# A change to a kernel

A Trainium2 kernel in Tile for eight cores. Each change is traced through the code before it is run; then its result is given, and at the end why.

## The inputs

From the reference program:

~~~python
D_MODEL = 1024
BATCH = 1
SEQ = 512
DEPTH = 1
CHUNK = 64
N_HEADS = 8
HEAD_DIM = 64
D_ATTN = N_HEADS * HEAD_DIM
LEFT_CHUNKS = 8
BAND = (LEFT_CHUNKS + 1) * CHUNK
REL_CLIP = 128
N_REL = 2 * REL_CLIP + 1
D_CONV = D_MODEL // 2
CONV_W = 31
N_BRANCH = 2
D_IN = 2 * D_CONV + 3 * D_ATTN + N_BRANCH * D_MODEL
PEER_HEADS = 8
PEER_NKEYS = 128
PEER_N = PEER_NKEYS * PEER_NKEYS
PEER_DQ = 256
PEER_DH = PEER_DQ // 2
PEER_TOPK = 16
PEER_BLOCK = 128
EPS = 1e-6
NEG_INF = -1e30
kernel_name = 'hybrid_conv_chunkattn_peer_adaln'
_drawn_inputs = setup_float32
def setup_float32(seed: int = 0) -> dict:
    key = jax.random.key(0)
    ks = jax.random.split(key, 24)
    f32 = jnp.float32
    def nrm(k, shape, scale):
        return jax.random.normal(k, shape, f32) * scale
    L, D = DEPTH, D_MODEL
    return {
        'x': nrm(ks[0], (BATCH, SEQ, D), 1.0),
        'c': nrm(ks[1], (BATCH, D), 1.0),
        'w_ada': nrm(ks[2], (L, D, 6 * D), 0.5 * D ** -0.5),
        'b_ada': nrm(ks[3], (L, 6 * D), 0.02),
        'norm1_g': 1.0 + nrm(ks[4], (L, D), 0.1),
        'norm2_g': 1.0 + nrm(ks[5], (L, D), 0.1),
        'w_in': nrm(ks[6], (L, D, D_IN), D ** -0.5),
        'conv_dw': nrm(ks[7], (L, CONV_W, D_CONV), CONV_W ** -0.5),
        'conv_b': nrm(ks[8], (L, D_CONV), 0.02),
        'conv_ln_g': 1.0 + nrm(ks[9], (L, D_CONV), 0.1),
        'conv_ln_b': nrm(ks[10], (L, D_CONV), 0.02),
        'w_conv_out': nrm(ks[11], (L, D_CONV, D), D_CONV ** -0.5),
        'q_norm_g': 1.0 + nrm(ks[12], (L, HEAD_DIM), 0.1),
        'k_norm_g': 1.0 + nrm(ks[13], (L, HEAD_DIM), 0.1),
        'rel_bias': nrm(ks[14], (L, N_HEADS, N_REL), 0.5),
        'w_attn_out': nrm(ks[15], (L, D_ATTN, D), D_ATTN ** -0.5),
        'w_out': nrm(ks[16], (L, D, D), D ** -0.5),
        'peer_wq': nrm(ks[17], (L, D, PEER_HEADS * PEER_DQ), D ** -0.5),
        'peer_keys': nrm(ks[18], (L, PEER_HEADS, 2, PEER_NKEYS, PEER_DH), PEER_DH ** -0.5),
        'peer_u': nrm(ks[19], (L, PEER_N, D), D ** -0.5),
        'peer_v': nrm(ks[20], (L, PEER_N, D), PEER_HEADS ** -0.5),
    }
def setup_float32(seed=0):
    import zlib
    import numpy as np
    out = dict(_drawn_inputs(seed))
    spreads = {}
    factors = {'b_ada': 4.096,
     'norm1_g': 4.14,
     'norm2_g': 2.697,
     'conv_b': 8.0,
     'conv_ln_g': 4.216,
     'conv_ln_b': 23.077,
     'q_norm_g': 8.0,
     'k_norm_g': 8.0,
     'rel_bias': 4.995}
    for name, (base, spread) in spreads.items():
        noise = np.random.default_rng([zlib.crc32(name.encode()), seed]).standard_normal(out[name].shape)
        drawn = base * np.exp(spread * noise) if base else spread * noise
        out[name] = __import__('jax').numpy.asarray(drawn.astype(out[name].dtype))
    for name, factor in factors.items():
        out[name] = (out[name] * factor).astype(out[name].dtype)
    return out
def setup_inputs():
    return {k: jnp.asarray(v).astype(jnp.bfloat16) for k, v in setup_float32(0).items()}
~~~

## The kernel

This version passes the check below. Parts that the changes do not touch are left out, as marked.

~~~python
from concourse import mybir
import concourse.bass as bass
from concourse.masks import make_identity
BF = mybir.dt.bfloat16
F32 = mybir.dt.float32
U32 = mybir.dt.uint32
ALU = mybir.AluOpType
AF = mybir.ActivationFunctionType
AX = mybir.AxisListType
EN = mybir.EngineType
GROUPS = [list(range(8))]
EPS = 1e-6
# ... lines 13 to 20 left out
def kernel(tc, ins, outs):
    nc = tc.nc
    V, S, T, P, Q = nc.vector, nc.scalar, nc.tensor, nc.gpsimd, nc.sync
    pid = nc.sync.partition_id()
    def exchange(dst, src, **kw):
        red = "reduce" in kw
        with tc.collective(replica_groups=GROUPS, shared_outs=[dst], shared_ins=[src] if red else [], sems=1) as cc:
            (r,) = cc.sems
            inc = cc.remote_dma_broadcast_einops(dst, src, remote_sem=r, **kw)
            cc.wait_inc(r, inc, acquire=[dst], acquire_for_writing=[src] if red else [])
    x, w_in = ins["x"], ins["w_in"]
    with tc.sbuf_pool(name="const", bufs=1) as cst, tc.sbuf_pool(name="big", bufs=1) as big, \
            tc.psum_pool(name="ps", bufs=8) as psp, tc.tile_pool(name="dr", bufs=1, space=bass.MemoryType.DRAM) as drp, \
            tc.manual_schedule(engines={EN.PE, EN.Activation, EN.DVE, EN.SP, EN.Pool}):
        def bank(dt=F32):
            return psp.tile([128, 512] if dt == F32 else [128, 1024], dt, tag="b", name="b")
        wa = big.tile([128, 16384], BF, tag="r1", name="xa")
        xt = wa[:, 6144:10240].rearrange("p (t n) -> p t n", t=4)
        wab = wa[:, 10240:12288].rearrange("p (b n) -> p b n", b=8)
        wqkv = wa[:, 12288:13824].rearrange("p (b n) -> p b n", b=8)
        wgt = wa[:, 13824:15872].rearrange("p (b n) -> p b n", b=8)
        wad = wa[:, 0:6144].rearrange("p (b n) -> p b n", b=8)
        ust = big.tile([128, 16, 1024], BF, tag="r2", name="ust")
        wy = big.tile([128, 16, 1024], BF, tag="wv", name="wy")
        wco, wao, wot = wy[:, 0:4, :], wy[:, 4:8, :], wy[:, 8:16, :]
        wqh = cst.tile([128, 8, 256], BF, name="wqh")
        keyT = cst.tile([128, 2, 128], BF, name="keyT")
        fr = tc.sbuf_pool(name="front", bufs=1)
        frp = fr.__enter__()
        ccol = frp.tile([128, 8], BF, name="ccol")
        S.dma_start(out=ccol[:], in_=ins["c"][0, :].rearrange("(p b) -> p b", b=8))
        brows = frp.tile([72, 128], BF, name="brows")
        rows_of = lambda n: ins[n][0, :].rearrange("(b p) -> b p", p=128)
# ... lines 54 to 70 stand in the diff
            wcol(wqkv[:, :, 64 * j:64 * j + 64], 1024 + 512 * j, 64)
        qkg = frp.tile([128, 2, 64], BF, name="qkg")
        for j, n in enumerate(("q_norm_g", "k_norm_g")):
            P.dma_start(out=qkg[:, j, :], in_=ins[n][0:1, :].to_broadcast([128, 64]))
        P.dma_start(out=brows[56:64, :], in_=rows_of("norm2_g"))
        P.dma_start(out=brows[64:68, :], in_=rows_of("conv_ln_g"))
        P.dma_start(out=brows[68:72, :], in_=rows_of("conv_ln_b"))
        cbrow = frp.tile([1, 64], BF, name="cbrow")
        xo = frp.tile([64, 1024], BF, name="xo")
        kst = frp.tile([128, 2, 128], BF, name="kst")
        def loads_a():
            for j in range(4):
                wcol(wab[:, :, 64 * j:64 * j + 64], 512 * (j // 2), 64)
# ... lines 84 to 103 stand in the diff
        V.tensor_copy(out=identf[:], in_=ident[:])
        flip = cst.tile([128, 128], BF, name="flip")
        P.memset(flip[:], 0.0)
        P.affine_select(out=flip[:], in_=flip[:], compare_op=ALU.not_equal, fill=1.0, base=-127,
                        pattern=[[1, 128]], channel_multiplier=1)
        onesf = cst.tile([128, 128], F32, name="onesf")
        V.memset(onesf[:], 1.0)
        onesb = cst.tile([128, 128], BF, name="onesb")
        V.memset(onesb[:], 1.0)
        meanb = cst.tile([128, 128], BF, name="meanb")
        V.memset(meanb[:], 1.0 / 1024)
        epst = cst.tile([128, 1], F32, name="epst")
        V.memset(epst[:], EPS)
        mhalf = cst.tile([128, 1], F32, name="mhalf")
        V.memset(mhalf[:], -0.5)
        dmy = cst.tile([128, 1], F32, name="dmy")
        iom = cst.tile([128, 128, 16], BF, name="iom")
        P.iota(iom[:], pattern=[[1, 128], [0, 16]], base=0, channel_multiplier=0, allow_small_or_imprecise_dtypes=True)
        cf = frp.tile([128, 3, 8], F32, name="cf")
        chl = frp.tile([128, 8, 2], BF, name="chl")
        S.activation(out=cf[:, 0, :], in_=ccol[:], func=AF.Tanh, scale=0.5)
        S.activation(out=dmy[:], in_=epst[:], func=AF.Sqrt)
        V.scalar_tensor_tensor(out=cf[:, 1, :], in0=cf[:, 0, :], scalar=1.0, in1=ccol[:], op0=ALU.add, op1=ALU.mult)
        V.tensor_scalar(out=cf[:, 2, :], in0=cf[:, 1, :], scalar1=0.5, scalar2=None, op0=ALU.mult)
        V.tensor_copy(out=chl[:, :, 0], in_=cf[:, 2, :])
        V.tensor_tensor(out=chl[:, :, 1], in0=cf[:, 2, :], in1=chl[:, :, 0], op=ALU.subtract)
        frow = frp.tile([1, 640], BF, name="frow")
        V.tensor_copy(out=frow[:, 0:384], in_=rb[:, 256:257].to_broadcast([1, 384]))
        for k in range(2):
            pf = bank()
            pc = bank(BF)
            T.transpose(pc[:, 0:1], rb[:, 128 - 128 * k:256 - 128 * k], ident[0:1, 0:1])
            rc = frp.tile([128, 1], BF, name="rc%d" % k)
            V.tensor_copy(out=rc[:], in_=pc[:, 0:1])
            T.matmul(pf[0:1, 0:128], lhsT=rc[:], rhs=flip[:], start=True, stop=True)
            V.tensor_copy(out=frow[:, 384 + 128 * k:512 + 128 * k], in_=pf[0:1, 0:128])
        fdr = drp.tile([1, 640], BF, name="fdr")
        Q.dma_start(out=fdr[:], in_=frow[:])
        mb = frp.tile([128, 512], BF, name="mb")
        fap = fdr[:]
        Q.dma_start(out=mb[:], in_=bass.AP(fap.tensor, fap.offset, [[1, 128], [1, 512]]))
        f1 = tc.sbuf_pool(name="f1", bufs=1)
        f1p = f1.__enter__()
        ss = frp.tile([128, 4], F32, name="ss")
        rs = frp.tile([128, 3, 4], F32, name="rs")
        rh = frp.tile([128, 4], BF, name="rh")
        junk = f1p.tile([128, 1024], BF, tag="rsb", name="junk")
        dg = f1p.tile([128, 4, 2, 128], BF, tag="dg", name="dg")
        pm = bank()
        def rms(t0, t1):
            for t in range(t0, t1):
                S.activation(out=junk[:], in_=xt[:, t, :], func=AF.Square, accum_out=ss[:, t:t + 1])
            r = slice(t0, t1)
            S.activation(out=rs[:, 0, r], in_=ss[:, r], func=AF.Sqrt, scale=1.0 / 1024, bias=epst[:])
            V.reciprocal(out=rs[:, 0, r], in_=rs[:, 0, r])
            V.tensor_copy(out=rh[:, r], in_=rs[:, 0, r])
            V.tensor_copy(out=rs[:, 1, r], in_=rh[:, r])
            V.tensor_tensor(out=rs[:, 2, r], in0=rs[:, 0, r], in1=rs[:, 1, r], op=ALU.subtract)
            for t in range(t0, t1):
                for z in range(2):
                    V.tensor_scalar(out=dg[:, t, z, :], in0=ident[:], scalar1=rs[:, 1 + z, t:t + 1], scalar2=None, op0=ALU.mult)
        def modcols(h):
            for k in range(3 * h, 3 * h + 3):
                for b in range(8):
                    T.matmul(pm[:, 2 * k:2 * k + 2], lhsT=wad[:, b, 128 * k:128 * k + 128], rhs=chl[:, b, :], start=b == 0, stop=b == 7)
        xrs = []
        def scaled(b, r):
            if b == len(xrs):
                xrs.append(bank())
            for t in r:
                for z in range(2):
                    T.matmul(xrs[b][:, 128 * t:128 * t + 128], lhsT=xt[:, t, 128 * b:128 * b + 128], rhs=dg[:, t, z, :], start=z == 0, stop=z == 1)
        pt = bank(BF)
        T.transpose(pt[:, 0:16], cw[:].rearrange("a b c -> a (b c)"), ident[0:16, 0:16])
        wtap = frp.tile([128, 16], F32, name="wtap")
        V.tensor_scalar(out=wtap[:], in0=pt[:, 0:16], scalar1=0.5, scalar2=None, op0=ALU.mult)
        id2 = frp.tile([128, 64], BF, name="id2")
        P.tensor_tensor(out=id2[:], in0=ident[:, 0:64], in1=ident[:, 64:128], op=ALU.add)
        dtap = frp.tile([128, 16, 64], BF, name="dtap")
        P.tensor_tensor(out=dtap[:], in0=id2[:].unsqueeze(1).to_broadcast([128, 16, 64]),
                        in1=wtap[:].unsqueeze(2).to_broadcast([128, 16, 64]), op=ALU.mult)
# ... lines 185 to 189 left out
        mc = frp.tile([128, 6], F32, name="mc")
        V.tensor_reduce(out=mc[:], in_=pm[:, 0:12].rearrange("p (k z) -> p k z", z=2), axis=AX.X, op=ALU.add)
        modx = cst.tile([128, 8, 6], F32, name="modx")
        exchange(modx[:], mc[:], repeat="R p f -> S p R f")
        V.tensor_copy(out=wab[0:1, 0, 0:1], in_=mc[0:1, 0:1])
        loads_a()
        rms(3, 4)
        pt = bank(BF)
        T.transpose(pt[:, 0:72], brows[:], ident[0:72, 0:72])
        bc = cst.tile([128, 72], F32, name="bc")
        V.tensor_copy(out=bc[:], in_=pt[:, 0:72])
        for b in range(4):
            scaled(b, range(3, 4))
        mod = cst.tile([128, 48], F32, name="mod")
        V.tensor_tensor(out=mod[:], in0=modx[:].rearrange("p r f -> p (r f)"), in1=bc[:, 0:48], op=ALU.add)
        a1 = cst.tile([128, 8], F32, name="a1")
        V.scalar_tensor_tensor(out=a1[:], in0=mod[:, 8:16], scalar=1.0, in1=bc[:, 48:56], op0=ALU.add, op1=ALU.mult)
        hh = f1p.tile([128, 8, 512], BF, name="hh")
        with tc.sbuf_pool(name="hp", bufs=5) as hp:
            h32s = []
            copier = [V.tensor_copy, V.tensor_copy, P.tensor_copy, S.copy, V.tensor_copy, P.tensor_copy, S.copy, V.tensor_copy]
            def wide(b):
                h32 = hp.tile([128, 512], F32, name="h32")
                S.activation(out=h32[:], in_=xrs[b][:], func=AF.Identity, scale=a1[:, b:b + 1], bias=mod[:, b:b + 1])
                h32s.append(h32)
            def low(b):
                for t in range(4):
                    T.matmul(pq[t][:, 0:128], lhsT=hls[b][:, 128 * t:128 * t + 128], rhs=wqkv[:, b, 0:128], start=False, stop=b == 7)
            hls = []
            for b in range(4):
                wide(b)
            pq = [bank() for _ in range(4)]
            copier[0](out=hh[:, 0, :], in_=h32s[0][:])
            for b in range(8):
                if b < 7:
                    copier[b + 1](out=hh[:, b + 1, :], in_=h32s[b + 1][:])
                hl = hp.tile([128, 512], BF, name="hl")
                hls.append(hl)
                V.tensor_tensor(out=hl[:], in0=h32s[b][:], in1=hh[:, b, :], op=ALU.subtract)
                for t in range(4):
                    T.matmul(pq[t][:, 0:192], lhsT=hh[:, b, 128 * t:128 * t + 128], rhs=wqkv[:, b, :], start=b == 0, stop=False)
                if b + 4 < 8:
                    scaled(b + 4, range(4))
                    wide(b + 4)
                if b > 0:
                    low(b - 1)
# ... lines 236 to 243 stand in the diff
        f2 = tc.sbuf_pool(name="f2", bufs=1, reuse_waits="tile")
        f2p = f2.__enter__()
        pab = [bank() for _ in range(2)]
# ... lines 247 to 262 stand in the diff
        tb = f1p.tile([128, 512], F32, tag="dg", name="tb")
        tb1 = f2p.tile([64, 512], F32, name="tb1")
        ta = f2p.tile([64, 512], F32, name="ta")
# ... lines 266 to 283 stand in the diff
            pg = bank()
            for b in range(8):
                T.matmul(pg[:], lhsT=wgt[:, b, 128 * j:128 * j + 128], rhs=hh[:, b, :], start=b == 0, stop=b == 7)
# ... lines 287 to 301 stand in the diff
            for e in engines:
                i = next(ublk)
                pu = bank(BF)
                for b in range(8):
                    T.transpose(pu[:, 128 * b:128 * b + 128], ust[:, i, 128 * b:128 * b + 128], ident[:])
                (V.tensor_copy if e == "v" else S.copy)(out=ut[:, :, i, :], in_=pu[:].rearrange("p (b e) -> p b e", b=8))
        gr = frp.tile([128, 8, 2, 64], BF, name="gr")
        send = frp.tile([128, 2, 4, 64], BF, name="send")
        recv = frp.tile([64, 2, 8, 64], BF, name="recv")
        pr = wa[:, 0:2048].rearrange("p (t n) -> p t n", t=4)
        st = f2p.tile([128, 4, 3], F32, name="st")
        pcv = bank()
        def conv(t):
            for p in range(16):
# ... lines 316 to 357 stand in the diff
            T.transpose(pt[:, 64 * b:64 * b + 64], xo[:, 128 * b:128 * b + 128], ident[0:64, 0:64])
        S.copy(out=xoT[:], in_=pt[:, 0:512].rearrange("p (b l) -> p b l", b=8))
        V.scalar_tensor_tensor(out=a2[:], in0=mod[:, 32:40], scalar=1.0, in1=bc[:, 56:64], op0=ALU.add, op1=ALU.mult)
        V.tensor_scalar(out=ga1[:], in0=mod[:, 16:24], scalar1=0.5, scalar2=None, op0=ALU.mult)
        utr("s")
        bns = f2p.tile([64, 6], F32, name="bns")
        mv = f2p.tile([64, 4], F32, name="mv")
        rc_, ra_ = recv[:, 1].rearrange("p r c -> p (r c)"), recv[:, 0].rearrange("p r c -> p (r c)")
        V.bn_stats(out=bns[:], in_=rc_)
# ... lines 367 to 373 stand in the diff
        for j in range(4):
            T.transpose(pz[:, 64 * j:64 * j + 64], zc[:, 128 * j:128 * j + 128], ident[0:64, 0:64])
        lnb = lambda z: bc[:, 64 + 4 * z:68 + 4 * z].unsqueeze(2).to_broadcast([128, 4, 64])
        tz = f2p.tile([128, 4, 64], F32, name="tz")
        vz = f2p.tile([128, 4, 64], F32, name="vz")
# ... lines 379 to 398 stand in the diff
        m1 = f2p.tile([128, 8, 64], F32, name="m1")
        m2 = f2p.tile([128, 8, 64], F32, name="m2")
        mg = f2p.tile([128, 8, 64], BF, name="mg")
        v8 = lambda t: t[:, 0:512].rearrange("p (d l) -> p d l", d=8)
# ... lines 403 to 431 stand in the diff
        V.tensor_copy(out=keyT[:], in_=pk[:, 0:256].rearrange("p (a b) -> p a b", a=2))
# ... lines 433 to 453 stand in the diff
                ps = bank()
                for t in (2 * g, 2 * g + 1):
                    for z in range(2):
                        c = 256 * (t % 2) + 128 * z
                        T.matmul(ps[:, c:c + 128], lhsT=qT[:, z, 128 * t:128 * t + 128], rhs=keyT[:, z, :], start=True, stop=True)
                psc.append(ps)
            r2t = big.tile([128, 2, 8192], BF, tag="r2", name="r2t")
            A = r2t[:, 0].rearrange("p (i t) -> p i t", i=16)
            oh = r2t[:, 1].rearrange("p (a z n k) -> p a z n k", a=2, z=2, n=128)
            xw = big.tile([128, 2, 4, 8, 16, 16], BF, tag="r1", name="xw")
# ... lines 464 to 470 stand in the diff
            dsm = ex.tile([128, 16, 16], BF, name="dsm")
            pos, last = 0, 0
            for a0, na, nb in rows:
                for q in range(na):
                    P.memset(stm[:, a0 + q, :], float(pos + nb * q))
# ... lines 476 to 501 stand in the diff
                sv = lp.tile([128, m, 16], F32, name="sv")
                si = lp.tile([128, m, 16], U32, name="si")
                ws_ = [lp.tile([128, 128], F32, name="wk%d" % j, bufs=1) for j in range(m)]
                src = lambda j: psc[tiles[j // 2] // 2][:, 256 * (tiles[j // 2] % 2) + 128 * (j % 2):][:, 0:128]
                for j in range(m):
                    V.max(out=sv[:, j, 0:8], in_=src(j))
                for j in range(m):
                    V.match_replace(out=ws_[j][:], in_to_replace=sv[:, j, 0:8], in_values=src(j), imm_value=NEG)
                for j in range(m):
                    V.max(out=sv[:, j, 8:16], in_=ws_[j][:])
                for j in range(m):
                    V.max_index(out=si[:, j, 0:8], in_max=sv[:, j, 0:8], in_values=src(j))
                for j in range(m):
                    V.max_index(out=si[:, j, 8:16], in_max=sv[:, j, 8:16], in_values=ws_[j][:])
                sv4 = sv[:].rearrange("p (h z) a -> p h z a", z=2)
                cand = lp.tile([128, nt, 50], F32, name="cand")
                pos = 0
                for a0, na, nb in rows:
                    n = na * nb
                    V.tensor_tensor(out=cand[:, :, pos:pos + n].rearrange("p h (a b) -> p h a b", b=nb),
                                    in0=sv4[:, :, 0, a0:a0 + na].unsqueeze(3).to_broadcast([128, nt, na, nb]),
                                    in1=sv4[:, :, 1, 0:nb].unsqueeze(2).to_broadcast([128, nt, na, nb]), op=ALU.add)
                    pos += n
                sf = lp.tile([128, m, 16], BF, name="sf")
                P.tensor_copy(out=sf[:], in_=si[:])
                sf4 = sf[:].rearrange("p (h z) a -> p h z a", z=2)
                dl = lp.tile([128, nt, 16], BF, name="dl")
                P.tensor_copy(out=dl[:, :, 0:1], in_=sf4[:, :, 0, 0:1])
                P.tensor_tensor(out=dl[:, :, 1:16], in0=sf4[:, :, 0, 1:16], in1=sf4[:, :, 0, 0:15], op=ALU.subtract)
                dlm = lp.tile([128, nt, 16, 16], BF, name="dlm")
                P.tensor_copy(out=dlm[:], in_=dl[:].unsqueeze(3).to_broadcast([128, nt, 16, 16]))
                sfm = lp.tile([128, nt, 16, 16], BF, name="sfm")
                P.tensor_copy(out=sfm[:], in_=sf4[:, :, 1, :].unsqueeze(3).to_broadcast([128, nt, 16, 16]))
# ... lines 535 to 545 left out
                V.tensor_tensor(out=e[:], in0=top[:], in1=top[:, :, 0:1].to_broadcast([128, nt, 16]), op=ALU.subtract)
# ... lines 547 to 559 left out
                over = lambda t: t.unsqueeze(2).to_broadcast(g4)
                const = lambda t: t.unsqueeze(1).to_broadcast(g4)
                ak = "p h a k -> p h k a"
                V.tensor_tensor(out=ge[:], in0=over(tf[:]), in1=const(stm[:]), op=ALU.is_ge)
                V.tensor_tensor(out=pd[:], in0=ge[:], in1=const(dsm[:]), op=ALU.mult)
                with nc.allow_low_precision(reason="sums of key indices below 128 are exact"):
                    V.tensor_reduce(out=bk[:], in_=pd[:].rearrange(ak), axis=AX.X, op=ALU.add)
                    V.tensor_tensor(out=pd[:], in0=ge[:], in1=dlm[:], op=ALU.mult)
                    V.tensor_reduce(out=L[:, :, 0, :], in_=pd[:].rearrange(ak), axis=AX.X, op=ALU.add)
                    V.tensor_tensor(out=bk[:], in0=tf[:], in1=bk[:], op=ALU.subtract)
                    V.tensor_tensor(out=ge[:], in0=over(bk[:]), in1=const(iom[:, 0:16, :]), op=ALU.is_equal)
                    V.tensor_tensor(out=pd[:], in0=ge[:], in1=sfm[:], op=ALU.mult)
                    V.tensor_reduce(out=L[:, :, 1, :], in_=pd[:].rearrange(ak), axis=AX.X, op=ALU.add)
                V.tensor_reduce(out=es[:, 0, :], in_=e[:], axis=AX.X, op=ALU.add)
                V.reciprocal(out=es[:, 1, :], in_=es[:, 0, :])
                V.tensor_tensor(out=L[:, :, 2, :], in0=e[:], in1=es[:, 1, :].unsqueeze(2).to_broadcast([128, nt, 16]), op=ALU.mult)
                lr = lp.tile([16 * nt, 8, 48], BF, name="lr")
                exchange(lr[:], L[:].rearrange("p t q c -> p t (q c)"), rearrange="R (S k) t f -> S (t k) R f")
                return lr
            def lists(tiles, lr):
                n = 16 * len(tiles)
                pl = bank(BF)
                ls = lp.tile([n, 3, 8, 16], BF, name="ls")
                V.tensor_copy(out=ls[:], in_=lr[:].rearrange("p r (q c) -> p q r c", q=3))
                for q in range(3):
                    T.transpose(pl[:, n * q:n * q + n], ls[:, q].rearrange("p r c -> p (r c)"), ident[0:n, 0:n])
# ... lines 586 to 588 left out
            def onehots(t, lt, c):
                oi, oj = oh[:, t % 2, 0], oh[:, t % 2, 1]
                mid = lambda q: lt[:, q, 16 * c:16 * c + 16].unsqueeze(1).to_broadcast([128, 128, 16])
                V.tensor_tensor(out=oj, in0=iom[:], in1=mid(1), op=ALU.is_equal)
                V.tensor_tensor(out=oi, in0=iom[:], in1=mid(0), op=ALU.is_equal)
                V.tensor_tensor(out=oi, in0=oi, in1=mid(2), op=ALU.mult)
            def spread(t):
                oi, oj = oh[:, t % 2, 0], oh[:, t % 2, 1]
                for g in range(4):
                    pw = bank()
                    for q in range(4):
                        k = 4 * g + q
                        T.matmul(pw[:, 128 * q:128 * q + 128], lhsT=oj[:, :, k], rhs=oi[:, :, k], start=True, stop=True)
                    S.copy(out=xw[:, 0, t, :, :, 4 * g:4 * g + 4], in_=pw[:].rearrange("p (t c i) -> p c i t", t=4, c=8))
                f = lambda a: a.rearrange("p r i l -> p r (i l)")
                exchange(f(xw[:, 1, t]), f(xw[:, 0, t]), rearrange="R p S f -> S p R f")
            def gated(t):
                av = A[:, :, 128 * t:128 * t + 128].rearrange("p i (r k) -> p i r k", r=8)
                V.tensor_tensor(out=av, in0=av, in1=xw[:, 1, t].rearrange("p r i k -> p i r k"), op=ALU.mult)
            red = ex.tile([128, 1024], BF, name="red")
            fib = ex.tile([128, 1024], BF, name="fib")
            own = lambda a, t: a[32 * t:32 * t + 16, :]
            def down(t, n):
                acc = bank()
                for i in range(16):
                    T.matmul(acc[:], lhsT=A[:, i, 128 * t:128 * t + 128], rhs=vt[:, i, 512 * n:512 * n + 512], start=i == 0, stop=i == 15)
                return acc
            def reduced(t, accs, cols):
                part = lp.tile([128, 1024], BF, name="part", bufs=2)
                for c, acc in zip(cols, accs):
                    V.tensor_tensor(out=part[:, c:c + 512], in0=acc[:], in1=ga2[:, c:c + 512], op=ALU.mult)
                c = slice(cols[0], cols[-1] + 512)
                exchange(own(red, t)[:, c], part[:, c], reduce="R (S k) d -> S k d", op=ALU.add)
            def final(t, c0=0, c1=1024):
                c = slice(c0, c1)
                V.tensor_tensor(out=own(fib, t)[:, c], in0=own(red, t)[:, c], in1=own(x1k, t)[:, c], op=ALU.add)
                ev = every[32 * t:32 * t + 16, :, c]
                exchange(ev, own(fib, t)[:, c], repeat="R p f -> S p R f")
                Q.dma_start(out=outs[0][0, 128 * t:128 * t + 128, c].rearrange("(r k) d -> k r d", r=8), in_=ev)
# ... lines 628 to 636 stand in the diff
            onehots(0, lt, 0)
            acts(2)
            spread(0)
            onehots(1, lt, 1)
            acts(2)
            spread(1)
            gated(0)
            a00 = down(0, 0)
            onehots(2, lt, 2)
            spread(2)
            a01 = down(0, 1)
            gated(1)
            onehots(3, lt, 3)
            a10 = down(1, 0)
            reduced(0, [a00, a01], [0, 512])
            spread(3)
            a11 = down(1, 1)
            gated(2)
            final(0)
            a20 = down(2, 0)
            reduced(1, [a10, a11], [0, 512])
            a21 = down(2, 1)
            gated(3)
# ... lines 660 to 668 left out
~~~

## The check

Each version is built for the chip and then run in the instruction-level simulator with its race detector on. The run must end, and the outputs must be finite and agree with the reference within bounds. A version can fail by a data race, a semaphore race, a deadlock, NaN or inf, wrong values, a read of memory that it has not written, or a refusal by the build. The simulator fills memory that was never written with NaN and refuses most reads of bytes that still belong to an earlier tile. Tile gives a tile its slot at its first write; tiles of one tag take their slots in the order in which the code first writes them, while other ready work may be reordered; a deadlock over slots is found when the kernel is built.

## Change 1, to the kernel above

~~~diff
--- before.py
+++ after.py
@@ -54,17 +54,22 @@
         S.dma_start(out=brows[0:48, :], in_=rows_of("b_ada"))
         S.dma_start(out=brows[48:56, :], in_=rows_of("norm1_g"))
         rb = frp.tile([1, 257], BF, name="rb")
-        Q.dma_start(out=rb[:], in_=ins["rel_bias"][0, bass.ds(pid, 1), :])
         cw = frp.tile([16, 2, 64], BF, name="cw")
         P.memset(cw[:], 0.0)
-        Q.dma_start(out=cw[0:15, :, :], in_=ins["conv_dw"][0, 0:30, bass.ds(pid * 64, 64)].rearrange("(a b) c -> a b c", b=2))
-        Q.dma_start(out=cw[15:16, 0, :], in_=ins["conv_dw"][0, 30:31, bass.ds(pid * 64, 64)])
-        for t in range(3):
+        def load_x(t):
             Q.dma_start(out=xt[:, t, :], in_=x[0, 128 * t:128 * t + 128, :])
-        for h in range(2):
+        def load_ada(h):
             Q.dma_start(out=wad[:, :, 384 * h:384 * h + 384],
                         in_=ins["w_ada"][0, :, 384 * h:384 * h + 384].rearrange("(p b) n -> p b n", b=8))
-        Q.dma_start(out=xt[:, 3, :], in_=x[0, 384:512, :])
+        load_x(0)
+        Q.dma_start(out=rb[:], in_=ins["rel_bias"][0, bass.ds(pid, 1), :])
+        load_x(1)
+        Q.dma_start(out=cw[0:15, :, :], in_=ins["conv_dw"][0, 0:30, bass.ds(pid * 64, 64)].rearrange("(a b) c -> a b c", b=2))
+        load_x(2)
+        Q.dma_start(out=cw[15:16, 0, :], in_=ins["conv_dw"][0, 30:31, bass.ds(pid * 64, 64)])
+        load_ada(0)
+        load_ada(1)
+        load_x(3)
         def wcol(dst, base, n):
             Q.dma_start(out=dst, in_=w_in[0, :, bass.ds(pid * n + base, n)].rearrange("(b p) n -> p b n", p=128))
         for j in range(3):
@@ -84,20 +89,21 @@
             for j in range(2):
                 wcol(wgt[:, :, 128 * j:128 * j + 128], 2560 + 1024 * j, 128)
             Q.dma_start(out=cbrow[:], in_=ins["conv_b"][0:1, bass.ds(pid * 64, 64)])
-            for g in range(3):
-                load_u(g)
+            load_u(0)
             Q.dma_start(out=wao, in_=ins["w_attn_out"][0].rearrange("(b p) n -> p b n", p=128))
+            Q.dma_start(out=wco, in_=ins["w_conv_out"][0].rearrange("(b p) n -> p b n", p=128))
             for t in range(4):
                 Q.dma_start(out=xo[16 * t:16 * t + 16, :], in_=x[0, bass.ds(pid * 16 + 128 * t, 16), :])
             Q.dma_start(out=wot, in_=ins["w_out"][0].rearrange("(b p) n -> p b n", p=128))
-            Q.dma_start(out=wco, in_=ins["w_conv_out"][0].rearrange("(b p) n -> p b n", p=128))
+            load_u(1)
         def load_u(g):
             Q.dma_start(out=ust[:, 4 * g:4 * g + 4, :],
                         in_=ins["peer_u"][0, 512 * g:512 * g + 512, :].rearrange("(i j) d -> j i d", j=128))
         def loads_b():
-            load_u(3)
+            load_u(2)
             Q.dma_start(out=wqh[:], in_=ins["peer_wq"][0, :, bass.ds(pid * 256, 256)].rearrange("(b p) n -> p b n", p=128))
             Q.dma_start(out=kst[:], in_=ins["peer_keys"][0, bass.ds(pid, 1)].rearrange("h z k d -> k (h z) d"))
+            load_u(3)
         ident = cst.tile([128, 128], BF, name="ident")
         make_identity(nc, ident[:])
         identf = cst.tile([128, 128], F32, name="identf")
@@ -236,8 +242,15 @@
             low(7)
         qk = frp.tile([128, 4, 128], F32, name="qk")
         vv = frp.tile([128, 4, 64], BF, name="vv")
-        for t in range(4):
-            (S.copy if t % 2 else V.tensor_copy)(out=qk[:, t, :], in_=pq[t][:, 0:128])
+        ssq = frp.tile([128, 8], F32, name="ssq")
+        sq = f1p.tile([128, 8, 64], F32, tag="rsb", name="sq")
+        for t in range(2, 4):
+            V.tensor_copy(out=qk[:, t, :], in_=pq[t][:, 0:128])
+        for t in range(2):
+            for a in range(2):
+                S.activation(out=sq[:, 2 * t + a, :], in_=pq[t][:, 64 * a:64 * a + 64], func=AF.Square, accum_out=ssq[:, 2 * t + a:2 * t + a + 1])
+        for t in range(2):
+            V.tensor_copy(out=qk[:, t, :], in_=pq[t][:, 0:128])
         V.memset(mb[64:128, 448:512], -1.0e30)
         a2 = cst.tile([128, 8], F32, name="a2")
         ga1 = cst.tile([128, 8], F32, name="ga1")
@@ -247,16 +260,13 @@
         for j in (1, 0):
             for b in range(8):
                 T.matmul(pab[j][:], lhsT=wab[:, b, 128 * j:128 * j + 128], rhs=hh[:, b, :], start=b == 0, stop=b == 7)
-        sq = f1p.tile([128, 8, 64], F32, tag="rsb", name="sq")
         qk8 = qk[:].rearrange("p t (a d) -> p (t a) d", a=2)
-        V.tensor_tensor(out=sq[:], in0=qk8, in1=qk8, op=ALU.mult)
-        ssq = f2p.tile([128, 8], F32, name="ssq")
-        V.tensor_reduce(out=ssq[:], in_=sq[:], axis=AX.X, op=ALU.add)
-        rq = f2p.tile([128, 8], F32, name="rq")
-        S.activation(out=rq[:], in_=ssq[:], func=AF.Sqrt, scale=1.0 / 64, bias=epst[:])
-        gq = f2p.tile([128, 2, 64], F32, name="gq")
-        V.tensor_scalar(out=gq[:, 0, :], in0=qkg[:, 0, :], scalar1=0.125, scalar2=None, op0=ALU.mult)
-        V.tensor_copy(out=gq[:, 1, :], in_=qkg[:, 1, :])
+        V.tensor_tensor(out=sq[:, 4:8, :], in0=qk8[:, 4:8, :], in1=qk8[:, 4:8, :], op=ALU.mult)
+        V.tensor_reduce(out=ssq[:, 4:8], in_=sq[:, 4:8, :], axis=AX.X, op=ALU.add)
+        rq = f2p.tile([128, 4, 2], F32, name="rq")
+        S.activation(out=rq[:].rearrange("p t a -> p (t a)"), in_=ssq[:], func=AF.Sqrt, scale=1.0 / 64, bias=epst[:])
+        gq = f2p.tile([128, 64], F32, name="gq")
+        V.scalar_tensor_tensor(out=gq[:], in0=qkg[:, 0, :], scalar=0.125, in1=qkg[:, 1, :], op0=ALU.mult, op1=ALU.mult)
         V.reciprocal(out=rq[:], in_=rq[:])
         u2 = frp.tile([128, 544], BF, name="u2")
         P.memset(u2[:], 0.0)
@@ -266,18 +276,19 @@
         S.activation(out=tb[:], in_=pab[1][:], func=AF.Tanh, scale=0.5)
         S.activation(out=tb1[:], in_=tb[0:64, :], func=AF.Identity, bias=onesf[0:64, 0:1])
         S.copy(out=ta[:], in_=pab[0][0:64, :])
-        P.tensor_tensor(out=u2[0:64, 30:542], in0=tb1[:], in1=ta[:], op=ALU.mult)
         for t in range(4):
             S.copy(out=vv[:, t, :], in_=pq[t][:, 128:192])
-        qn = f2p.tile([128, 4, 2, 64], F32, name="qn")
-        V.tensor_tensor(out=sq[:], in0=qk8, in1=rq[:].unsqueeze(2).to_broadcast([128, 8, 64]), op=ALU.mult)
-        V.tensor_tensor(out=qn[:], in0=sq[:].rearrange("p (t a) d -> p t a d", a=2),
-                        in1=gq[:].unsqueeze(1).to_broadcast([128, 4, 2, 64]), op=ALU.mult)
-        hl6 = f2p.tile([128, 4, 3, 2, 64], BF, name="hl6")
-        V.tensor_copy(out=hl6[:, :, 0:2, 0, :], in_=qn[:])
-        V.tensor_tensor(out=hl6[:, :, 0, 1, :], in0=qn[:, :, 0, :], in1=hl6[:, :, 0, 0, :], op=ALU.subtract)
-        V.tensor_tensor(out=hl6[:, :, 2, 0, :], in0=qn[:, :, 1, :], in1=hl6[:, :, 1, 0, :], op=ALU.subtract)
-        V.tensor_copy(out=hl6[:, :, 1:3, 1, :], in_=hl6[:, :, 1:3, 0, :])
+        qn = f2p.tile([128, 2, 4, 64], F32, name="qn")
+        hl5 = f2p.tile([128, 4, 5, 64], BF, name="hl5")
+        qk4 = qk[:].rearrange("p t (a d) -> p t a d", a=2)
+        P.tensor_tensor(out=qn[:, 0], in0=qk4[:, :, 0, :], in1=rq[:, :, 0:1].to_broadcast([128, 4, 64]), op=ALU.mult)
+        P.tensor_copy(out=hl5[:, :, 0, :], in_=qn[:, 0])
+        P.tensor_tensor(out=hl5[:, :, 1, :], in0=qn[:, 0], in1=hl5[:, :, 0, :], op=ALU.subtract)
+        V.tensor_tensor(out=qn[:, 1], in0=qk4[:, :, 1, :], in1=gq[:].unsqueeze(1).to_broadcast([128, 4, 64]), op=ALU.mult)
+        V.tensor_tensor(out=qn[:, 1], in0=qn[:, 1], in1=rq[:, :, 1:2].to_broadcast([128, 4, 64]), op=ALU.mult)
+        V.tensor_copy(out=hl5[:, :, 2, :], in_=qn[:, 1])
+        V.tensor_copy(out=hl5[:, :, 3, :], in_=hl5[:, :, 2, :])
+        V.tensor_tensor(out=hl5[:, :, 4, :], in0=qn[:, 1], in1=hl5[:, :, 2, :], op=ALU.subtract)
         V.scalar_tensor_tensor(out=u2[64:128, 29:541], in0=tb[64:128, :], scalar=1.0, in1=pab[0][64:128, :], op0=ALU.add, op1=ALU.mult)
         gs = f2p.tile([128, 2, 512], BF, name="gs")
         def gate(j):
@@ -287,15 +298,14 @@
             S.activation(out=gs[:, j, :].rearrange("p (s t k) -> p s t k", s=8, t=4),
                          in_=pg[:].rearrange("p (t s k) -> p s t k", t=4, s=8), func=AF.Tanh, scale=0.5)
         gate(0)
+        P.tensor_tensor(out=u2[0:64, 30:542], in0=tb1[:], in1=ta[:], op=ALU.mult)
         qkT = f2p.tile([128, 3, 512], BF, name="qkT")
-        for j in range(3):
+        for j in (1, 2, 0):
+            w = 64 if j == 2 else 128
             pt = bank(BF)
             for t in range(4):
-                T.transpose(pt[:, 128 * t:128 * t + 128], hl6[:, t, j, :, :].rearrange("p a d -> p (a d)"), ident[:])
-            if j == 1:
-                S.copy(out=qkT[:, j, :], in_=pt[:, 0:512])
-            else:
-                V.tensor_copy(out=qkT[:, j, :], in_=pt[:, 0:512])
+                T.transpose(pt[0:w, 128 * t:128 * t + 128], hl5[:, t, 2 * j:2 * j + w // 64, :].rearrange("p a d -> p (a d)"), ident[:])
+            (S.copy if j == 2 else V.tensor_copy)(out=qkT[0:w, j, :], in_=pt[0:w, 0:512])
         ut = big.tile([128, 8, 16, 128], BF, tag="ut", name="ut")
         ublk = iter(range(16))
         def utr(*engines):
@@ -316,42 +326,52 @@
                 T.matmul(pcv[:, 64 * t:64 * t + 64], lhsT=u2[:, 128 * t + 2 * p:128 * t + 2 * p + 128], rhs=dtap[:, p, :], start=p == 0, stop=False)
             T.matmul(pcv[:, 64 * t:64 * t + 64], lhsT=onesb[0:1, :], rhs=cbrow[:], start=False, stop=True)
         conv(0)
-        conv(1)
-        for t in range(4):
+        def score(t):
             n = 128 * t + 128
             psc = bank()
             T.matmul(psc[:, 0:n], lhsT=qkT[:, 0, 128 * t:n], rhs=qkT[:, 1, 0:n], start=True, stop=False)
-            T.matmul(psc[:, 0:n], lhsT=qkT[:, 0, 128 * t:n], rhs=qkT[:, 2, 0:n], start=False, stop=False)
+            T.matmul(psc[:, 0:n], lhsT=qkT[0:64, 0, 128 * t:n], rhs=qkT[0:64, 2, 0:n], start=False, stop=False)
             T.matmul(psc[:, 0:n], lhsT=flip[:], rhs=mb[:, 512 - n:512], start=False, stop=True)
             V.tensor_reduce(out=st[:, t, 0:1], in_=psc[:, 0:n], axis=AX.X, op=ALU.max, negate=True)
             S.activation(out=pr[:, t, 0:n], in_=psc[:, 0:n], func=AF.Exp, bias=st[:, t, 0:1], accum_out=st[:, t, 1:2])
-        conv(2)
-        conv(3)
-        S.copy(out=send[:, 1], in_=pcv[:, 0:256].rearrange("p (t c) -> p t c", t=4))
-        exchange(recv[:, 1], send[:, 1], rearrange="R (S k) t c -> S (t k) R c")
-        V.reciprocal(out=st[:, :, 2], in_=st[:, :, 1])
         pT = wa[:, 2048:4096].rearrange("p (t k n) -> p t k n", t=4, k=4)
-        po = bank()
         def turn(t):
             pt = bank(BF)
             for k in range(t + 1):
                 T.transpose(pt[:, 128 * k:128 * k + 128], pr[:, t, 128 * k:128 * k + 128], ident[:])
             V.tensor_copy(out=pT[:, t, 0:t + 1, :], in_=pt[:, 0:128 * t + 128].rearrange("p (k q) -> p k q", q=128))
+        for t in range(4):
+            score(t)
+        conv(1)
+        conv(2)
         turn(0)
+        turn(1)
+        conv(3)
+        S.copy(out=send[:, 1], in_=pcv[:, 0:256].rearrange("p (t c) -> p t c", t=4))
+        exchange(recv[:, 1], send[:, 1], rearrange="R (S k) t c -> S (t k) R c")
+        turn(2)
+        turn(3)
+        po = bank()
         for t in range(4):
-            if t < 3:
-                turn(t + 1)
             for k in range(t + 1):
                 T.matmul(po[:, 64 * t:64 * t + 64], lhsT=pT[:, t, k, :], rhs=vv[:, k, :], start=k == 0, stop=k == t)
+        V.reciprocal(out=st[:, :, 2], in_=st[:, :, 1])
         V.tensor_tensor(out=send[:, 0], in0=po[:, 0:256].rearrange("p (t c) -> p t c", t=4),
                         in1=st[:, :, 2:3].to_broadcast([128, 4, 64]), op=ALU.mult)
         exchange(recv[:, 0], send[:, 0], rearrange="R (S k) t c -> S (t k) R c")
         gate(1)
-        exchange(gr[:], gs[:], rearrange="R p g (S l) -> S p R g l")
         f2.__exit__(None, None, None)
         f1.__exit__(None, None, None)
         f2 = tc.sbuf_pool(name="f3", bufs=1, reuse_waits="tile")
         f2p = f2.__enter__()
+        ga2 = cst.tile([128, 1024], F32, name="ga2")
+        for n in range(2):
+            pg = bank()
+            for j in range(4):
+                dga = f2p.tile([128, 128], F32, name="dga%d" % j)
+                P.tensor_scalar(out=dga[:], in0=identf[:], scalar1=mod[:, 40 + 4 * n + j:41 + 4 * n + j], scalar2=None, op0=ALU.mult)
+                T.matmul(pg[:, 128 * j:128 * j + 128], lhsT=onesf[:], rhs=dga[:], start=True, stop=True)
+            S.copy(out=ga2[:, 512 * n:512 * n + 512], in_=pg[:])
         xoT = cst.tile([128, 8, 64], F32, name="xoT")
         pt = bank(BF)
         for b in range(8):
@@ -367,7 +387,18 @@
         V.bn_aggr(out=mv[:, 0:2], in_=bns[:])
         P.tensor_scalar(out=mv[:, 2:3], in0=mv[:, 1:2], scalar1=EPS, scalar2=None, op0=ALU.add)
         P.tensor_tensor(out=mv[:, 3:4], in0=mv[:, 2:3], in1=mhalf[0:64, :], op=ALU.pow)
-        utr("s", "s")
+        exchange(gr[:], gs[:], rearrange="R p g (S l) -> S p R g l")
+        V.tensor_copy(out=ust[0:1, 8, 0:1], in_=recv[0:1, 0, 0, 0:1])
+        loads_b()
+        pa = bank(BF)
+        for j in range(4):
+            T.transpose(pa[:, 64 * j:64 * j + 64], ra_[:, 128 * j:128 * j + 128], ident[0:64, 0:64])
+        aT = f2p.tile([128, 4, 64], BF, name="aT")
+        V.tensor_copy(out=aT[:], in_=pa[:, 0:256].rearrange("p (j l) -> p j l", j=4))
+        pya, pyc = bank(), bank()
+        for d in range(8):
+            for j in range(4):
+                T.matmul(pya[:, 64 * d:64 * d + 64], lhsT=wao[:, j, 128 * d:128 * d + 128], rhs=aT[:, j, :], start=j == 0, stop=j == 3)
         zc = f2p.tile([64, 512], BF, name="zc")
         V.tensor_scalar(out=zc[:], in0=rc_, scalar1=mv[:, 0:1], scalar2=mv[:, 3:4], op0=ALU.subtract, op1=ALU.mult)
         pz = bank(BF)
@@ -379,20 +410,10 @@
         V.tensor_tensor(out=vz[:], in0=pz[:, 0:256].rearrange("p (j l) -> p j l", j=4), in1=lnb(0), op=ALU.mult)
         V.tensor_tensor(out=vz[:], in0=vz[:], in1=lnb(1), op=ALU.add)
         S.activation(out=tz[:], in_=vz[:], func=AF.Tanh, scale=0.5)
-        V.tensor_copy(out=ust[0:1, 12, 0:1], in_=recv[0:1, 0, 0, 0:1])
-        loads_b()
-        pa = bank(BF)
-        for j in range(4):
-            T.transpose(pa[:, 64 * j:64 * j + 64], ra_[:, 128 * j:128 * j + 128], ident[0:64, 0:64])
-        aT = f2p.tile([128, 4, 64], BF, name="aT")
-        V.tensor_copy(out=aT[:], in_=pa[:, 0:256].rearrange("p (j l) -> p j l", j=4))
         yT = f2p.tile([128, 4, 64], BF, name="yT")
         V.scalar_tensor_tensor(out=yT[:], in0=tz[:], scalar=1.0, in1=vz[:], op0=ALU.add, op1=ALU.mult)
         S.activation(out=dmy[:], in_=epst[:], func=AF.Sqrt)
-        pya, pyc = bank(), bank()
-        for d in range(8):
-            for j in range(4):
-                T.matmul(pya[:, 64 * d:64 * d + 64], lhsT=wao[:, j, 128 * d:128 * d + 128], rhs=aT[:, j, :], start=j == 0, stop=j == 3)
+        utr("s")
         for d in range(8):
             for j in range(4):
                 T.matmul(pyc[:, 64 * d:64 * d + 64], lhsT=wco[:, j, 128 * d:128 * d + 128], rhs=yT[:, j, :], start=j == 0, stop=j == 3)
@@ -403,29 +424,35 @@
         V.scalar_tensor_tensor(out=m2[:], in0=gr[:, :, 1, :], scalar=1.0, in1=v8(pya), op0=ALU.add, op1=ALU.mult)
         V.scalar_tensor_tensor(out=m1[:], in0=gr[:, :, 0, :], scalar=1.0, in1=v8(pyc), op0=ALU.add, op1=ALU.mult)
         V.scalar_tensor_tensor(out=mg[:], in0=m1[:], scalar=0.5, in1=m2[:], op0=ALU.mult, op1=ALU.add)
-        utr("s", "s", "s")
-        pw = bank()
+        utr("s", "s")
+        pw = [bank(), bank()]
         for d in range(8):
             for j in range(8):
-                T.matmul(pw[:, 64 * d:64 * d + 64], lhsT=wot[:, j, 128 * d:128 * d + 128], rhs=mg[:, j, :], start=j == 0, stop=j == 7)
+                T.matmul(pw[d // 4][:, 64 * (d % 4):64 * (d % 4) + 64], lhsT=wot[:, j, 128 * d:128 * d + 128], rhs=mg[:, j, :], start=j == 0, stop=j == 7)
         x1T = cst.tile([128, 8, 64], F32, name="x1T")
-        bc8 = lambda t: t.unsqueeze(2).to_broadcast([128, 8, 64])
-        V.tensor_tensor(out=m1[:], in0=v8(pw), in1=bc8(ga1[:]), op=ALU.mult)
-        V.tensor_tensor(out=x1T[:], in0=m1[:], in1=xoT[:], op=ALU.add)
+        bch = lambda t, n: t[:, 4 * n:4 * n + 4].unsqueeze(2).to_broadcast([128, 4, 64])
         s1 = f2p.tile([128, 8, 64], BF, name="s1")
-        S.activation(out=s1[:], in_=x1T[:], func=AF.Square)
-        V.tensor_tensor(out=m2[:], in0=x1T[:], in1=bc8(a2[:]), op=ALU.mult)
+        for n in range(2):
+            h = slice(4 * n, 4 * n + 4)
+            V.tensor_tensor(out=m1[:, h], in0=pw[n][:, 0:256].rearrange("p (d l) -> p d l", d=4), in1=bch(ga1, n), op=ALU.mult)
+            V.tensor_tensor(out=x1T[:, h], in0=m1[:, h], in1=xoT[:, h], op=ALU.add)
+            S.activation(out=s1[:, h], in_=x1T[:, h], func=AF.Square)
+        utr("s", "s")
         pss = bank()
         for d in range(8):
             T.matmul(pss[:, 0:64], lhsT=meanb[:], rhs=s1[:, d, :], start=d == 0, stop=d == 7)
+        for n in range(2):
+            V.tensor_tensor(out=m2[:, 4 * n:4 * n + 4], in0=x1T[:, 4 * n:4 * n + 4], in1=bch(a2, n), op=ALU.mult)
         r2 = f2p.tile([128, 64], F32, name="r2")
         S.activation(out=r2[:], in_=pss[:, 0:64], func=AF.Sqrt, bias=epst[:])
         V.reciprocal(out=r2[:], in_=r2[:])
-        V.tensor_tensor(out=m1[:], in0=m2[:], in1=r2[:].unsqueeze(1).to_broadcast([128, 8, 64]), op=ALU.mult)
         h2 = cst.tile([128, 8, 64], BF, name="h2")
-        V.tensor_tensor(out=h2[:], in0=m1[:], in1=bc8(mod[:, 24:32]), op=ALU.add)
-        h2a = cst.tile([128, 8, 8, 64], BF, name="h2a")
-        exchange(h2a[:].rearrange("p r b l -> p r (b l)"), h2[:].rearrange("p b l -> p (b l)"), repeat="R p f -> S p R f")
+        h2a = cst.tile([128, 2, 8, 4, 64], BF, name="h2a")
+        for n in range(2):
+            h = slice(4 * n, 4 * n + 4)
+            V.tensor_tensor(out=m1[:, h], in0=m2[:, h], in1=r2[:].unsqueeze(1).to_broadcast([128, 4, 64]), op=ALU.mult)
+            V.tensor_tensor(out=h2[:, h], in0=m1[:, h], in1=mod[:, 24 + 4 * n:28 + 4 * n].unsqueeze(2).to_broadcast([128, 4, 64]), op=ALU.add)
+            exchange(h2a[:, n].rearrange("p r b l -> p r (b l)"), h2[:, h].rearrange("p b l -> p (b l)"), repeat="R p f -> S p R f")
         pk = bank(BF)
         for j in range(2):
             T.transpose(pk[:, 128 * j:128 * j + 128], kst[:, j, :], ident[:])
@@ -433,21 +460,30 @@
         rest = 16 - next(ublk)
         ublk = iter(range(16 - rest, 16))
         utr(*("vs" * 8)[:rest])
+        x1p = f2p.tile([128, 8, 4, 32], F32, name="x1p")
+        P.memset(x1p[:], 0.0)
+        P.tensor_copy(out=x1p[:, :, :, 0:16], in_=x1T[:].rearrange("p d (t k) -> p d t k", t=4))
+        x1k = cst.tile([128, 1024], F32, name="x1k")
+        for n in range(2):
+            px = bank()
+            for j in range(4):
+                T.transpose(px[:, 128 * j:128 * j + 128], x1p[:, 4 * n + j].rearrange("p t k -> p (t k)"), identf[:])
+            S.copy(out=x1k[:, 512 * n:512 * n + 512], in_=px[:])
         S.activation(out=dmy[:], in_=epst[:], func=AF.Gelu)
         f2.__exit__(None, None, None)
         fr.__exit__(None, None, None)
         with tc.sbuf_pool(name="ex", bufs=1, reuse_waits="tile") as ex, tc.sbuf_pool(name="lp", bufs=1, reuse_waits="tile") as lp:
             vt = big.tile([128, 16, 1024], BF, tag="wv", name="vt")
-            P.tensor_copy(out=vt[0:1, 0, 0:1], in_=h2a[0:1, 0, 0, 0:1])
+            P.tensor_copy(out=vt[0:1, 0, 0:1], in_=h2a[0:1, 0, 0, 0, 0:1])
             for i in range(0, 16, 4):
                 Q.dma_start(out=vt[:, i:i + 4, :],
                             in_=ins["peer_v"][0, 128 * i:128 * i + 512, :].rearrange("(i j) d -> j i d", j=128))
-            h2t = h2a[:].rearrange("p r b (t k) -> p b t r k", t=4)
+            h2t = [h2a[:, b // 4, :, b % 4, :].rearrange("p r (t k) -> p t r k", t=4) for b in range(8)]
             qT = ex.tile([128, 2, 512], BF, name="qT")
             for z in range(2):
                 pqq = bank()
                 for b in range(8):
-                    T.matmul(pqq[:], lhsT=wqh[:, b, 128 * z:128 * z + 128], rhs=h2t[:, b], start=b == 0, stop=b == 7)
+                    T.matmul(pqq[:], lhsT=wqh[:, b, 128 * z:128 * z + 128], rhs=h2t[b], start=b == 0, stop=b == 7)
                 (S.copy if z else V.tensor_copy)(out=qT[:, z, :], in_=pqq[:])
             psc = []
             for g in range(2):
@@ -464,7 +500,7 @@
             def act(i):
                 pa = bank()
                 for b in range(8):
-                    T.matmul(pa[:], lhsT=ut[:, b, i, :], rhs=h2t[:, b], start=b == 0, stop=b == 7)
+                    T.matmul(pa[:], lhsT=ut[:, b, i, :], rhs=h2t[b], start=b == 0, stop=b == 7)
                 S.activation(out=A[:, i, :], in_=pa[:], func=AF.Gelu)
             rows = [(0, 1, 16), (1, 1, 8), (2, 1, 5), (3, 1, 4), (4, 1, 3), (5, 3, 2), (8, 8, 1)]
             stm = ex.tile([128, 16, 16], BF, name="stm")
@@ -476,26 +512,6 @@
                     P.memset(dsm[:, a0 + q, :], float(pos + nb * q - last))
                     last = pos + nb * q
                 pos += na * nb
-            x1p = ex.tile([128, 8, 4, 32], F32, name="x1p")
-            P.memset(x1p[:], 0.0)
-            P.tensor_copy(out=x1p[:, :, :, 0:16], in_=x1T[:].rearrange("p d (t k) -> p d t k", t=4))
-            dga = ex.tile([128, 8, 128], F32, name="dga")
-            for j in range(8):
-                P.tensor_scalar(out=dga[:, j], in0=identf[:], scalar1=mod[:, 40 + j:41 + j], scalar2=None, op0=ALU.mult)
-            def rows_x1():
-                for n in range(2):
-                    px = bank()
-                    for j in range(4):
-                        T.transpose(px[:, 128 * j:128 * j + 128], x1p[:, 4 * n + j].rearrange("p t k -> p (t k)"), identf[:])
-                    S.copy(out=x1k[:, 512 * n:512 * n + 512], in_=px[:])
-            def rows_ga2():
-                for n in range(2):
-                    pg = bank()
-                    for j in range(4):
-                        T.matmul(pg[:, 128 * j:128 * j + 128], lhsT=onesf[:], rhs=dga[:, 4 * n + j], start=True, stop=True)
-                    S.copy(out=ga2[:, 512 * n:512 * n + 512], in_=pg[:])
-            x1k = cst.tile([128, 1024], F32, name="x1k")
-            ga2 = cst.tile([128, 1024], F32, name="ga2")
             def route(tiles, mid):
                 nt = len(tiles)
                 m = 2 * nt
@@ -628,9 +644,7 @@
             nxt = iter(range(16))
             acts = lambda n: [act(next(nxt)) for _ in range(n)]
             lr = route([0, 1, 2, 3], lambda: acts(7))
-            rows_x1()
             acts(3)
-            rows_ga2()
             acts(2)
             lt = lists([0, 1, 2, 3], lr)
             every = big.tile([128, 8, 1024], BF, tag="ut", name="every")
~~~

### Trace

1. Hunks in order.
 - Loads: `rb`, `cw`, `xt`, `wad` reordered on the SP queue.
 - `loads_a`/`loads_b`: `load_u(0)`, `load_u(1)` early; 2 and 3 later.
 - q/k squares: ACT fills `ssq[:, 0:4]` from `pq[0..1]`; `sq` (tag rsb) starts earlier; `ssq` moves to `frp`.
 - Norm: `rq` is [128,4,2], `gq` is one product, `hl5` replaces `hl6`.
 - `u2` product moves behind `gate(0)`.
 - `qkT` third part is 64 rows.
 - Scores, conv and `turn` reordered; the `gr` exchange moves past `f2.__exit__`; `ga2` is built in f3.
 - Tail: `pa`/`pya` earlier, `pw` over two banks, `h2a` in two halves, `x1p` in f3.

2. Loads. `P.memset(cw[:], 0.0)` stands before both DMAs into `cw`. The three groups cover all of `cw` that matters: 15 rows, one half row, and the zeroed last half. `load_x(0..3)` and `load_ada(0..1)` write the same `wa` slices as before. Closed.

3. Does any `ust` block stay unloaded? `load_u(g)` writes blocks 4g to 4g+3, and g = 0, 1, 2, 3 each occur once. The marker moves from block 12 to `ust[0:1, 8, 0:1]`, inside group 2, so `load_u(2)` waits for that write and hence for `recv`. Group 3 follows on the same queue. `loads_a` calls `load_u` only after its definition. `utr` takes 1+1+2+2 = 6 blocks; `next(ublk)` then gives 6, `rest` is 10, and blocks 6 to 15 follow. Closed.

4. `ssq`. The columns are 2t+a. ACT writes 0, 1, 2, 3 for t = 0, 1; the reduction over `sq[:, 4:8, :]` writes 4 to 7 for t = 2, 3. All eight exist before the Sqrt. `sq` needs 8·64·4 = 2048 bytes, which is `junk`'s size; `junk`'s last printed use is in `rms(3, 4)`, well before. ACT and VectorE both read `pq[0]`. The Trainium skill says that two engines on one bank and quadrant collide even for two reads; both accesses are tile accesses, and Tile serializes a same-bank pair within a tensor. Meanwhile V's first copies are on banks 2 and 3. Closed.

5. Arithmetic of the scores. Before: (q·rq·gq/8)·(k·rk·gk). Now q carries only rq, and k carries 0.125·gq·gk·rk. The dot product is the same. `hl5` slots: 0 q high, 1 q low, 2 and 3 k high, 4 k low. For j=0 the slice is 0:2, for j=1 it is 2:4, for j=2 it is 4:5 with w=64. The matmuls give qh·kh + ql·kh, then, over 64 rows, qh·kl. Rows 64:128 of `qkT[:, 2]` are never written; the reader takes `qkT[0:64, 2, 0:n]`. GpSimd operands here are `qk`, `rq`, `qn`, `hl5`, all SBUF. Closed.

6. `u2`. The conv reads it after the moved product; the zeroing memset is earlier on the same engine, and `tb1` and `ta` are unchanged tiles of f2. P waits on `rq`, which needs V and ACT work issued earlier than any wait on P's result. No cycle.

7. Banks around attention. Four `pq` and two `pab` are live, then `pg`: seven. Later `pcv` stays, with four `psc` and rotating `pt`. ACT issues the four Exps before the `send` copy, and V the four reductions before the `turn` copies, so each bank's readers come ahead of later demands. conv(0) closes its group before conv(1) opens in the same bank, so the cleared bits of a `start` do no harm. `po` is written after all turns. In the tail `pya` is held, `pyc` is first written after `pz` and the `utr` bank, then two `pw` join: far below eight. Closed.

8. Is `gs` still intact when it is sent? It is an f2 tile, and `exchange(gr[:], gs[:], ...)` now follows both exits and writes into f3. By printed sizes f1 holds 2048 + 2048 + 8192 = 12288 bytes. With f2 stacked above in allocation order, rq 32, gq 256, tb1 2048, ta 2048, qn 2048 and hl5 2560 precede `gs`, which then begins at about 21280 from f1's base. The f3 tiles sum to dga 2048, bns and mv 64, aT 512, zc/tz/vz 3072, yT 512, m1 and m2 4096, mg and s1 2048, r2 256, x1p 4096: 16704 in all. Placed from f1's base, f3 never reaches `gs`; ahead of the exchange only the dga tiles, `bns` and `mv` are written. Lines 185 to 189 are left out, but an added f1 tile would only push `gs` higher. Whether the builder objects to an access after its pool's exit is not shown, so this remains a risk, not a finding.

9. `ga2`. Each `dga%d` is used for n=0 and n=1; the second write waits for the first matmul, already ahead on the PE. `mod` and `identf` are `cst` tiles written early. `ga2` columns 512n + 128j carry `mod` column 40+4n+j, as before.

10. `pw` halves. d = 0..3 go to bank 0 and d = 4..7 to bank 1, columns 64·(d % 4); V reads 0:256 of each with `ga1` 4n to 4n+3. `s1` is complete before `pss`. `m2`'s rewrite follows its use in `mg` on the same engine.

11. `h2a` is [128,2,8,4,64], 8192 bytes as before. Each half sends 4·64 = 256 elements into [128,8,256], disjoint regions, each exchange with its own wait and destination. `h2t[b]` picks half b//4 and row b%4; its order t, r, k is unchanged. The marker on `vt` reads half 0, which is written. `x1k` uses `x1T` before f3 exits.

12. Space: f2 shrinks by 800 bytes, `frp` gains 32, `ex` loses 8192, and f3 stays below f1 plus f2.

13. Every changed value has a writer, the new score algebra agrees and bank demand is modest. The riskiest access is the late read of `gs`; the layout sum in step 8 closes it on bytes, leaving only the builder's attitude open. The forecast is a pass, with moderate confidence.

Verdict before the run: it passes the check (chance of passing: 57 in 100).

### Result

The version deadlocked.

~~~text
concourse.bass_interp.DeadlockException: Deadlock detected!
Core 0, ins I-749, BassTilePoolBoundary (release boundary of pool f2) from kernel.py::363 deadlocked waiting for instruction I-814, InstRemoteDMABroadcastHostgenTriggerAnt from kernel.py::29 to complete in instruction I-749
Core 0, ins I-749, BassTilePoolBoundary (release boundary of pool f2) from kernel.py::363 deadlocked waiting for instruction I-1985, BassTileRelease from test.py::541 to start in instruction I-749
Core 0, ins I-751, BassTilePoolBoundary (alloc boundary of pool f3) from kernel.py::366 deadlocked waiting for instruction I-749, BassTilePoolBoundary (release boundary of pool f2) from kernel.py::363 to start in instruction I-751
Core 0, ins I-757, InstTensorScalarPtr from kernel.py::372 deadlocked waiting for instruction I-751, BassTilePoolBoundary (alloc boundary of pool f3) from kernel.py::366 to complete in instruction I-757
Core 0, ins I-758, InstMatmult from kernel.py::373 deadlocked waiting for instruction I-757, InstTensorScalarPtr from kernel.py::372 to complete in instruction I-758
Core 0, ins I-758, InstMatmult from kernel.py::373 deadlocked waiting for instruction I-751, BassTilePoolBoundary (alloc boundary of pool f3) from kernel.py::366 to complete in instruction I-758
Core 0, ins I-760, InstTensorScalarPtr from kernel.py::372 deadlocked waiting for instruction I-751, BassTilePoolBoundary (alloc boundary of pool f3) from kernel.py::366 to complete in instruction I-760
Core 0, ins I-760, InstTensorScalarPtr from kernel.py::372 deadlocked waiting for instruction I-757, InstTensorScalarPtr from kernel.py::372 to start in instruction I-760
Core 0, ins I-761, InstMatmult from kernel.py::373 de
~~~

## Trying a fix

Step 8 left the late read of `gs` as an open risk, and it is the fault. The message says that I-749, the release boundary of `f2`, waits for I-814, a broadcast trigger raised in `exchange`. The boundary of `f3`, I-751, waits for I-749; the `dga` writes I-757 and I-760 and the matmul I-758 wait in turn. The rest is cut. `gs` is an `f2` tile, and the change moved `exchange(gr[:], gs[:], ...)` behind `f2.__exit__` and the first `f3` work. The boundary needs a read that the scheduled order places after work waiting for that boundary. The send must therefore be issued before the exit. Holding `gs` in `frp` would also do, but costs 2048 bytes per partition while `hp` is open. No other printed `f1` or `f2` tile is used after its exit.

~~~diff
--- before.py
+++ after.py
@@ -361,4 +361,5 @@
         exchange(recv[:, 0], send[:, 0], rearrange="R (S k) t c -> S (t k) R c")
         gate(1)
+        exchange(gr[:], gs[:], rearrange="R p g (S l) -> S p R g l")
         f2.__exit__(None, None, None)
         f1.__exit__(None, None, None)
@@ -388,5 +389,4 @@
         P.tensor_scalar(out=mv[:, 2:3], in0=mv[:, 1:2], scalar1=EPS, scalar2=None, op0=ALU.add)
         P.tensor_tensor(out=mv[:, 3:4], in0=mv[:, 2:3], in1=mhalf[0:64, :], op=ALU.pow)
-        exchange(gr[:], gs[:], rearrange="R p g (S l) -> S p R g l")
         V.tensor_copy(out=ust[0:1, 8, 0:1], in_=recv[0:1, 0, 0, 0:1])
         loads_b()
~~~

With the send behind `gate(1)`, every printed reader of `gs` precedes the `f2` boundary, so I-749 waits only for earlier work. This is the place that the passing kernel used; `gr` lies in `frp` and is read much later, and no byte or PSUM bank is added. The cut message may hide a second fault in the new `f3` work or in the reordered tail; the recounted banks and tiles show none. Chance of passing: 85 in 100.

The patched version passed the check.

The pass confirms that sending `gs` ahead of the `f2` exit removes the deadlock, and no second fault showed; the patched version was not run on a chip. The patch cures the fault for the check and adds no needless order. It gives up one part of the change, the later place of the `gr` exchange. Allocating `gs` from `frp` is another place to mend and would keep it; no printed run tests that.

## Why change 1 failed

The deciding rule comes from the message: a pool's release boundary waits for the accesses to its tiles, wherever they stand in the code, and the alloc boundary of the next pool on its bytes waits for that release. `tc.manual_schedule(engines={...})` keeps the engines in written order, so the send could not be moved up ahead of the new pool's work. The printed part of the message shows the waits of f2's boundary on the send and of f3's work on that boundary; the wait of the send behind f3's work is in the part that is cut, and is read from the written order. Before the change the exchange stood just ahead of f2's exit.

On a chip. The build stops while the instructions are being ordered, so no program exists and nothing reaches a chip.

The trace in hindsight. Step 8 reached the right line and asked the wrong question: "Is `gs` still intact when it is sent?" Its byte totals, 21280 and 16704, recount correctly. They cover overlapping addresses, while "Whether the builder objects to an access after its pool's exit is not shown, so this remains a risk, not a finding" left the ordering untested.

The diff prints the removed exchange above `f2.__exit__` and the added one below `f2 = tc.sbuf_pool(name="f3", bufs=1, reuse_waits="tile")`, after the `dga` tiles. Writing down who waits for whom gives f2's release after the exchange, f3 after that release, and the exchange after f3's work. `reuse_waits="tile"` does not spare f3: its alloc boundary still waits for f2's release boundary as a whole.

Step 13 is right that the layout sum closes the access on bytes, but it forecast a pass with the ordering, which it calls the builder's attitude, still open; that forecast is the false step. Step 12's space figures have no bearing on the fault.

To carry over. When a change moves a tile's last reader past the exit of its pool in a manually scheduled kernel, trace the waits as well as the bytes: the alloc boundary of a next pool on the old pool's bytes waits for the old pool's release, so a reader that must run after any of that new pool's work, through its engine's order or through a wait, closes a cycle.
